# A change to a kernel

A Trainium2 kernel in Tile for eight cores. Each change is traced through the code before it is run; then its result is given, and at the end why.

## The inputs

From the reference program:

~~~python
D_MODEL = 4096
BATCH = 1
SEQ = 256
DEPTH = 1
MIX_WIDTH = 2 * D_MODEL
D_SSM = MIX_WIDTH // 2
SSM_HEADDIM = 64
SSM_HEADS = D_SSM // SSM_HEADDIM
SSM_GROUPS = 8
SSM_HEADS_PER_GROUP = SSM_HEADS // SSM_GROUPS
SSM_STATE = 128
SSM_CHUNK = 128
D_XBC = D_SSM + 2 * SSM_GROUPS * SSM_STATE
D_LRU = MIX_WIDTH - D_SSM
LRU_BLOCK = 256
LRU_HEADS = D_LRU // LRU_BLOCK
LRU_C = 8.0
CONV_WIDTH = 4
NORM_EPS = 1e-5
DEEPNORM_ALPHA = (2.0 * DEPTH) ** 0.25
DEEPNORM_BETA = (8.0 * DEPTH) ** -0.25
SPLIT_SIZES = (D_SSM, D_XBC, SSM_HEADS, D_LRU, D_LRU)
SPLIT_POINTS = tuple(int(v) for v in np.cumsum(SPLIT_SIZES)[:-1])
D_IN_PROJ = sum(SPLIT_SIZES)
kernel_name = "hymba_style_ssd_rglru_deepnorm"
_first_inputs = setup_float32
_narrow_inputs = setup_float32
~~~

The reference program's inputs, by name, type and shape, before any split over the cores:

~~~text
x: bfloat16 [1, 256, 4096]
w_in: bfloat16 [1, 4096, 18496]
ssd_conv_w: bfloat16 [1, 4, 6144]
ssd_conv_b: bfloat16 [1, 6144]
ssd_dt_bias: bfloat16 [1, 64]
ssd_a_log: bfloat16 [1, 64]
ssd_d: bfloat16 [1, 64]
ssd_norm_w: bfloat16 [1, 4096]
lru_conv_w: bfloat16 [1, 4, 4096]
lru_conv_b: bfloat16 [1, 4096]
lru_wa: bfloat16 [1, 16, 256, 256]
lru_ba: bfloat16 [1, 16, 256]
lru_wx: bfloat16 [1, 16, 256, 256]
lru_bx: bfloat16 [1, 16, 256]
lru_lambda: bfloat16 [1, 4096]
w_out: bfloat16 [1, 8192, 4096]
ln_g: bfloat16 [1, 4096]
ln_b: bfloat16 [1, 4096]
~~~

## The kernel

This version passes the check below. Lines that stand in the diff are not repeated here, as marked.

~~~python
import ml_dtypes
import numpy as np
import concourse.bass as bass
import concourse.tile as tile
from concourse import mybir
from concourse.libnrt import PhysicalAddress, get_dma_mask_from_physical, logical_to_physical_core_id
A = mybir.ActivationFunctionType
OP = mybir.AluOpType
BF = mybir.dt.bfloat16
F32 = mybir.dt.float32
ALL = ("core_a", "core_b", "hbm")
ALPHA = 2.0 ** 0.25
EPS = 1e-5
S = 256
KT = 32
GROUPS = [list(range(8))]
def input_shard_spec():
    return {
        "w_out": (None, None, ALL),
        "ssd_dt_bias": (None, ALL),
        "ssd_a_log": (None, ALL),
        "ssd_d": (None, ALL),
        "ssd_norm_w": (None, ALL),
        "lru_conv_w": (None, None, ALL),
        "lru_conv_b": (None, ALL),
        "lru_wa": (None, ALL, None, None),
        "lru_ba": (None, ALL, None),
        "lru_wx": (None, ALL, None, None),
        "lru_bx": (None, ALL, None),
        "lru_lambda": (None, ALL),
        "ln_g": (None, ALL),
        "ln_b": (None, ALL),
    }
def _consts(nc):
    bf = ml_dtypes.bfloat16
    s = np.arange(128)[:, None]
    l = np.arange(256)[None, :]
    strict = (l > s).astype(np.float32)
    causal = (l >= s).astype(np.float32)
    mk = np.concatenate([strict, strict, causal], axis=1)
    sel = np.zeros((24, 8, 128), np.float32)
    for sp in range(3):
        for r in range(8):
            sel[sp * 8 + r, r, :] = 1.0
    e8 = np.zeros((8, 512), np.float32)
    for r in range(8):
        e8[r, r * 64:(r + 1) * 64] = 1.0
    return (
        nc.inline_tensor(np.eye(128).astype(bf), name="c_id"),
        nc.inline_tensor(mk.astype(bf), name="c_mk"),
        nc.inline_tensor(sel.reshape(24, 1024).astype(bf), name="c_sel"),
        nc.inline_tensor(e8.astype(bf), name="c_e8"),
    )
def kernel(tc: tile.TileContext, ins: dict, outs: list) -> None:
    nc = tc.nc
    out = outs[0]
    x = ins["x"]
    w_in = ins["w_in"]
    w_out = ins["w_out"]
    c_id, c_mk, c_sel, c_e8 = _consts(nc)
    with (
        tc.sbuf_pool(name="const", bufs=1) as cp,
        tc.sbuf_pool(name="wst", bufs=13) as wp,
        tc.sbuf_pool(name="work", bufs=1) as kp,
        tc.sbuf_pool(name="rot", bufs=2) as rp,
        tc.psum_pool(name="acc", bufs=4) as pa,
        tc.psum_pool(name="two", bufs=2) as pm,
        tc.psum_pool(name="zg", bufs=2) as pz,
    ):
        ident = cp.tile([128, 128], BF, name="ident")
        nc.scalar.dma_start(out=ident[:], in_=c_id[:, :])
        def bank(name, shape=(128, 512), dt_=F32):
            return pa.tile(list(shape), dt_, name=name, tag="a")
        xT = cp.tile([128, KT, S], BF, name="xT")
        xcs = [None] * 8
        def x_chunk(c):
            t = rp.tile([128, 2, 512], BF, name="xc", tag="xc", bufs=2)
            nc.sync.dma_start(
# ... lines 79 to 84 stand in the diff
            n = 4 // split
            for i in range(split):
                r0 = c * 512 + i * n * 128
                nc.sync.dma_start(
                    out=t[:, i * n:(i + 1) * n, :],
                    in_=w_in[0, r0:r0 + n * 128, bass.ds(pid * 512 + off, 512)].rearrange("(k p) c -> p k c", p=128))
            return t
        def wo_block(b):
            t = wp.tile([128, 4, 512], BF, name="wo", tag="w")
            nc.sync.dma_start(
                out=t[:], in_=w_out[0, b * 512:(b + 1) * 512, :].rearrange("(k p) c -> p k c", p=128))
            return t
        def bc_block(c, k0=0, k1=4, t=None):
            if t is None:
                t = wp.tile([128, 4, 2, 128], BF, name="wbc", tag="wbc", bufs=4)
            for q in range(2):
                nc.sync.dma_start(
                    out=t[:, k0:k1, q, :],
                    in_=w_in[0, c * 512 + k0 * 128:c * 512 + k1 * 128,
                             bass.ds(pid * 128 + (8192 + q * 1024), 128)].rearrange("(k p) c -> p k c", p=128))
            return t
        prow = cp.tile([66, 128], BF, name="prow")
        dcol8 = cp.tile([8, 1], BF, name="dcol8")
        hb = cp.tile([128, 2, 8], BF, name="hb")
        cw, cb_ = ins["ssd_conv_w"], ins["ssd_conv_b"]
        def params_a(pid):
            dma = nc.gpsimd.dma_start
            for k in range(4):
                dma(out=prow[k * 4:(k + 1) * 4, :],
                    in_=cw[0, k, bass.ds(pid * 512, 512)].rearrange("(j c) -> j c", c=128))
            dma(out=prow[16:20, :], in_=cw[0, :, bass.ds(pid * 128 + 4096, 128)])
            dma(out=prow[20:24, :], in_=cw[0, :, bass.ds(pid * 128 + 5120, 128)])
            dma(out=prow[24:28, :], in_=cb_[0, bass.ds(pid * 512, 512)].rearrange("(j c) -> j c", c=128))
            dma(out=prow[28:29, :], in_=cb_[0:1, bass.ds(pid * 128 + 4096, 128)])
            dma(out=prow[29:30, :], in_=cb_[0:1, bass.ds(pid * 128 + 5120, 128)])
        def params_b():
            dma = nc.gpsimd.dma_start
            dma(out=prow[30:34, :], in_=ins["ssd_norm_w"][0, :].rearrange("(j c) -> j c", c=128))
            dma(out=prow[34:50, :], in_=ins["lru_conv_w"][0, :, :].rearrange("k (j c) -> (k j) c", c=128))
            dma(out=prow[50:54, :], in_=ins["lru_conv_b"][0, :].rearrange("(j c) -> j c", c=128))
            dma(out=prow[54:58, :], in_=ins["lru_ba"][0, :, :].rearrange("h (j c) -> (h j) c", c=128))
            dma(out=prow[58:62, :], in_=ins["lru_bx"][0, :, :].rearrange("h (j c) -> (h j) c", c=128))
            dma(out=prow[62:66, :], in_=ins["lru_lambda"][0, :].rearrange("(j c) -> j c", c=128))
            dma(out=dcol8[:], in_=ins["ssd_d"][0, :].unsqueeze(1))
            dma(out=hb[:, 0, :], in_=ins["ssd_dt_bias"][0:1, :].to_broadcast([128, 8]))
            dma(out=hb[:, 1, :], in_=ins["ssd_a_log"][0:1, :].to_broadcast([128, 8]))
        wdt = cp.tile([128, KT, 8], BF, name="wdt")
        sel = cp.tile([24, 1024], BF, name="sel")
        e8 = cp.tile([8, 512], BF, name="e8")
        masks = cp.tile([128, 512 + 256], BF, name="masks")
        mask0 = masks[:, 0:512]
        cmask = masks[:, 512:768]
        lng = cp.tile([128, 2, 512], BF, name="lng")
        xres = cp.tile([128, 2, 512], BF, name="xres")
        wga = cp.tile([128, 2, 2, 256], BF, name="wga")
        wgx = cp.tile([128, 2, 2, 256], BF, name="wgx")
        params_b()
        params_a(nc.gpsimd.partition_id())
        wxs, wls, wbs = [], [], []
        for c in range(8):
            if c == 0:
                t0 = wp.tile([128, 4, 512], BF, name="w", tag="w")
                t1 = wp.tile([128, 4, 512], BF, name="w", tag="w")
                tb = None
                for i in range(2):
                    for t, off in ((t0, 4096), (t1, 10304)):
                        nc.sync.dma_start(
                            out=t[:, 2 * i:2 * i + 2, :],
# ... lines 153 to 160 stand in the diff
                continue
            wxs.append(w_block(c, 4096))
            if c + 1 < 8:
                x_chunk(c + 1)
            wbs.append(bc_block(c))
            wls.append(w_block(c, 10304))
            if c == 3:
                nc.sync.dma_start(
                    out=wdt[:],
                    in_=w_in[0, :, bass.ds(pid * 8 + 10240, 8)].rearrange("(k p) c -> p k c", p=128))
                nc.sync.dma_start(out=e8[:], in_=c_e8[:, :])
            if c == 5:
                nc.sync.dma_start(out=sel[:], in_=c_sel[:, :])
                nc.sync.dma_start(out=masks[:], in_=c_mk[:, :])
        wzs = [w_block(c, 0) for c in range(8)]
        for h in range(2):
            nc.sync.dma_start(out=wga[:, h], in_=ins["lru_wa"][0, h].rearrange("(k p) c -> p k c", p=128))
            nc.sync.dma_start(out=wgx[:, h], in_=ins["lru_wx"][0, h].rearrange("(k p) c -> p k c", p=128))
        wlg = [w_block(c, 14400) for c in range(8)]
        wo_tiles = [wo_block(b) for b in range(16)]
# ... lines 181 to 188 stand in the diff
        ps_dt = bank("psdt")
        ps_lx = [pz.tile([128, 2, 256], F32, name=f"pslx{i}", tag="z") for i in range(2)]
        def transposes(c):
            tp = pm.tile([128, 4, 256], BF, name="tp", tag="m")
# ... lines 193 to 198 stand in the diff
            kt = 4 * c + k
            st, sp = kt == 0, kt == KT - 1
            for j in range(4):
                nc.tensor.matmul(ps_x[j // 2][:, j % 2, :], lhsT=wxs[c][:, k, j * 128:(j + 1) * 128],
                                 rhs=xT[:, kt, :], start=st and j % 2 == 0, stop=sp, skip_group_check=True)
            for q in range(2):
                nc.tensor.matmul(ps_x[2][:, q, :], lhsT=wbs[c][:, k, q, :], rhs=xT[:, kt, :],
                                 start=st and q == 0, stop=sp, skip_group_check=True)
            for j in range(4):
                nc.tensor.matmul(ps_lx[j // 2][:, j % 2, :], lhsT=wls[c][:, k, j * 128:(j + 1) * 128],
                                 rhs=xT[:, kt, :], start=st and j % 2 == 0, stop=sp, skip_group_check=True)
        def projdt(kt):
            for h in range(2):
                nc.tensor.matmul(ps_dt[:, h * 8:(h + 1) * 8], lhsT=xT[:, kt, h * 128:(h + 1) * 128],
                                 rhs=wdt[:, kt, :], start=kt == 0 and h == 0, stop=kt == KT - 1,
                                 skip_group_check=True)
        pcol = cp.tile([128, 66], F32, name="pcol")
        dcol = cp.tile([128, 4], F32, name="dcol")
        def col(i):
            return pcol[:, i:i + 1]
        ea = kp.tile([128, 8], F32, name="ea")
        c8 = cp.tile([128, 4], F32, name="c8")
        transposes(0)
        for c in range(8):
            for k in range(4):
                projA(c, k)
                if k == 1 and c + 1 < 8:
                    transposes(c + 1)
            if c == 4:
                pps = pm.tile([128, 66], BF, name="pps", tag="m")
                nc.tensor.transpose(pps[:], prow[:], ident[0:66, 0:66])
                nc.vector.tensor_copy(pcol[:], pps[:])
                dps = pm.tile([128, 4], F32, name="dps", tag="m")
                for j in range(4):
                    nc.tensor.matmul(dps[:, j:j + 1], lhsT=e8[:, j * 128:(j + 1) * 128], rhs=dcol8[:], start=j == 0,
                                     stop=j == 3, skip_group_check=True)
                nc.vector.tensor_copy(dcol[:], dps[:])
                nc.scalar.activation(ea[:], hb[:, 1, :], A.Exp)
                nc.scalar.activation(c8[:], pcol[:, 62:66], A.Softplus, scale=-1.0)
                nc.vector.tensor_scalar(out=c8[:], in0=c8[:], scalar1=-8.0, scalar2=None, op0=OP.mult)
# ... lines 239 to 467 stand in the diff
~~~

## The check

Each version is built for the chip and then run in the instruction-level simulator with its race detector on. The run must end, and the outputs must be finite and agree with the reference within bounds. A version can fail by a data race, a semaphore race, a deadlock, NaN or inf, wrong values, a read of memory that it has not written, or a refusal by the build. The simulator fills memory that was never written with NaN and refuses most reads of bytes that still belong to an earlier tile. Tile gives a tile its slot at its first write; tiles of one tag take their slots in the order in which the code first writes them, while other ready work may be reordered; a deadlock over slots is found when the kernel is built. The race detector takes semaphore waits and drains, with what follows from them, as order. Queue order serves between TensorE's matmuls and transposes, except in the row-tile case below; on another engine it does not order a compute instruction's write after an earlier compute instruction's read, whatever the distance. It also counts as data races, when nothing orders them, two engines on one PSUM bank and 32-partition quadrant, reads included; two matmuls from different row tiles of one tiling mode into one bank and quadrant; and two Pool instructions in which different Q7 cores both read or both write the same 16 partitions, the cores being counted from each operand's start partition. A wait on an engine's compute instruction covers its earlier compute instructions. Most reads of SBUF or PSUM bytes last written under another tensor's name are refused, padding included.

## Change 1, to the kernel above

~~~diff
--- before.py
+++ after.py
@@ -79,6 +79,7 @@
                 out=t[:], in_=x[0, :, c * 512:(c + 1) * 512].rearrange("(h p) c -> p h c", p=128))
             xcs[c] = t
         x_chunk(0)
+        x_chunk(1)
         pid = nc.sync.partition_id()
         def w_block(c, off, split=1):
             t = wp.tile([128, 4, 512], BF, name="w", tag="w")
@@ -153,8 +154,6 @@
                             in_=w_in[0, i * 256:(i + 1) * 256, bass.ds(pid * 512 + off, 512)].rearrange(
                                 "(k p) c -> p k c", p=128))
                     tb = bc_block(0, 2 * i, 2 * i + 2, tb)
-                    if i == 0:
-                        x_chunk(1)
                 wxs.append(t0)
                 wls.append(t1)
                 wbs.append(tb)
@@ -181,8 +180,15 @@
         nc.sync.dma_start(out=xres[:], in_=x[0, :, bass.ds(pid * 512, 512)].rearrange("(h p) c -> p h c", p=128))
         nc.sync.dma_start(out=lng[:, 0, :], in_=ins["ln_g"][0:1, :].to_broadcast([128, 512]))
         nc.sync.dma_start(out=lng[:, 1, :], in_=ins["ln_b"][0:1, :].to_broadcast([128, 512]))
-        ones = cp.tile([128, 128], BF, name="ones")
+        warm = cp.tile([128, 512], BF, name="warm")
+        nc.vector.memset(warm[:], 0.0)
+        wps = pm.tile([128, 512], F32, name="wps", tag="m")
+        for _ in range(6):
+            nc.tensor.matmul(wps[:], lhsT=warm[:, 0:128], rhs=warm[:], start=True, stop=True, skip_group_check=True)
+        ones = cp.tile([128, 1], BF, name="ones")
         nc.vector.memset(ones[:], 1.0 / 512.0)
+        identf = cp.tile([128, 128], F32, name="identf")
+        nc.gpsimd.tensor_copy(identf[:], ident[:])
         epsc = cp.tile([128, 1], F32, name="epsc")
         nc.vector.memset(epsc[:], EPS)
         ps_x = [pa.tile([128, 2, 256], F32, name=f"psx{i}", tag="a") for i in range(3)]
@@ -193,6 +199,10 @@
             for k in range(4):
                 for h in range(2):
                     nc.tensor.transpose(tp[:, k, h * 128:(h + 1) * 128], xcs[c][:, h, k * 128:(k + 1) * 128], ident[:])
+            if c == 0:
+                for k in range(4):
+                    (nc.vector.tensor_copy if k % 2 == 0 else nc.scalar.copy)(xT[:, k, :], tp[:, k, :])
+                return
             nc.vector.tensor_copy(xT[:, 4 * c:4 * c + 2, :], tp[:, 0:2, :])
             nc.scalar.copy(xT[:, 4 * c + 2:4 * c + 4, :], tp[:, 2:4, :])
         def projA(c, k):
@@ -239,229 +249,259 @@
             if c >= 4:
                 for kt in range(8 * (c - 4), 8 * (c - 3)):
                     projdt(kt)
-        dt = kp.tile([128, 2, 8], F32, name="dt")
-        dtb = kp.tile([128, 2, 8], F32, name="dtb")
-        nc.vector.tensor_tensor(out=dtb[:], in0=ps_dt[:, 0:16].rearrange("p (h r) -> p h r", h=2),
-                                in1=hb[:, 0, :].unsqueeze(1).to_broadcast([128, 2, 8]), op=OP.add)
-        nc.scalar.activation(dt[:], dtb[:], A.Softplus)
-        adt = kp.tile([128, 2, 8], F32, name="adt")
-        nc.vector.scalar_tensor_tensor(out=adt[:], in0=dt[:], scalar=-1.0,
-                                       in1=ea[:].unsqueeze(1).to_broadcast([128, 2, 8]), op0=OP.mult, op1=OP.mult)
-        asp = kp.tile([128, 2, 3, 8], BF, name="asp")
-        res1 = kp.tile([128, 2, 8], F32, name="res1")
-        res2 = kp.tile([128, 2, 8], F32, name="res2")
-        nc.vector.tensor_copy(asp[:, :, 0, :], adt[:])
-        nc.vector.tensor_tensor(out=res1[:], in0=adt[:], in1=asp[:, :, 0, :], op=OP.subtract)
-        nc.vector.tensor_copy(asp[:, :, 1, :], res1[:])
-        nc.vector.tensor_tensor(out=res2[:], in0=res1[:], in1=asp[:, :, 1, :], op=OP.subtract)
-        nc.vector.tensor_copy(asp[:, :, 2, :], res2[:])
-        aps = bank("aps", (24, 256), BF)
-        for h in range(2):
-            nc.tensor.transpose(aps[:, h * 128:(h + 1) * 128], asp[:, h].rearrange("p a b -> p (a b)"), ident[:])
-        adtT = kp.tile([24, 256], BF, name="adtT")
-        nc.vector.tensor_copy(adtT[:], aps[:])
-        cv = kp.tile([128, 6, 256], F32, name="cv", tag="B6")
-        def conv(dst, src, wcol, bcol):
-            nc.scalar.activation(dst, src, A.Identity, scale=wcol(3), bias=bcol)
-            for d in (1, 2, 3):
-                nc.vector.scalar_tensor_tensor(out=dst[:, d:256], in0=src[:, 0:256 - d], scalar=wcol(3 - d),
-                                               in1=dst[:, d:256], op0=OP.mult, op1=OP.add)
-        xbc = kp.tile([128, 6, 256], BF, name="xbc")
-        def xw(j):
-            return (lambda k: col(k * 4 + j)) if j < 4 else (lambda k: col(16 + (j - 4) * 4 + k))
-        for grp in ((4, 5), (0, 1), (2, 3)):
-            for j in grp:
-                conv(cv[:, j, :], ps_x[j // 2][:, j % 2, :], xw(j), col(24 + j))
-            nc.scalar.activation(xbc[:, grp[0]:grp[1] + 1, :], cv[:, grp[0]:grp[1] + 1, :], A.Silu)
-        rawl = kp.tile([128, 4, 256], F32, name="rawl", tag="rawl")
-        for i in range(2):
-            nc.scalar.copy(rawl[:, 2 * i:2 * i + 2, :], ps_lx[i][:])
-        cbp = bank("cbp")
-        nc.tensor.matmul(cbp[:, 0:256], lhsT=xbc[:, 4, 0:128], rhs=xbc[:, 5, :], start=True, stop=True,
-                         skip_group_check=True)
-        nc.tensor.matmul(cbp[:, 256:384], lhsT=xbc[:, 4, 128:256], rhs=xbc[:, 5, 128:256], start=False, stop=True,
-                         skip_group_check=True)
-        cbm = kp.tile([128, 384], BF, name="cbm")
-        nc.vector.tensor_tensor(out=cbm[:, 0:256], in0=cbp[:, 0:256], in1=cmask, op=OP.mult)
-        nc.vector.tensor_tensor(out=cbm[:, 256:384], in0=cbp[:, 256:384], in1=cmask[:, 0:128], op=OP.mult)
-        xtp = pa.tile([128, 2, 512], BF, name="xtp", tag="a")
-        for h in range(2):
-            for j in range(4):
-                nc.tensor.transpose(xtp[:, h, j * 128:(j + 1) * 128], xbc[:, j, h * 128:(h + 1) * 128], ident)
-        xdt = kp.tile([128, 2, 8, 64], BF, name="xdt")
-        for h in range(2):
-            nc.vector.tensor_tensor(out=xdt[:, h], in0=xtp[:, h, :].rearrange("p (r c) -> p r c", r=8),
-                                    in1=dt[:, h, :].unsqueeze(2).to_broadcast([128, 8, 64]), op=OP.mult)
-        e0 = kp.tile([128, 8, 256], BF, name="e0", tag="e0")
-        e1 = kp.tile([128, 8, 128], BF, name="e1", tag="e1")
-        for q in range(4):
-            rps = pa.tile([128, 2, 256], F32, name="rps", tag="a")
+        with tc.manual_schedule(engines={mybir.EngineType.Activation}):
+            dt = kp.tile([128, 2, 8], F32, name="dt")
+            dtb = kp.tile([128, 2, 8], F32, name="dtb")
+            nc.vector.tensor_tensor(out=dtb[:], in0=ps_dt[:, 0:16].rearrange("p (h r) -> p h r", h=2),
+                                    in1=hb[:, 0, :].unsqueeze(1).to_broadcast([128, 2, 8]), op=OP.add)
+            nc.scalar.activation(dt[:], dtb[:], A.Softplus)
+            pre = kp.tile([128, 1], F32, name="pre")
+            nc.scalar.activation(pre[:], epsc[:], A.Silu)
+            adt = kp.tile([128, 2, 8], F32, name="adt")
+            nc.vector.scalar_tensor_tensor(out=adt[:], in0=dt[:], scalar=-1.0,
+                                           in1=ea[:].unsqueeze(1).to_broadcast([128, 2, 8]), op0=OP.mult, op1=OP.mult)
+            asp = kp.tile([128, 2, 3, 8], BF, name="asp")
+            res1 = kp.tile([128, 2, 8], F32, name="res1")
+            res2 = kp.tile([128, 2, 8], F32, name="res2")
+            nc.vector.tensor_copy(asp[:, :, 0, :], adt[:])
+            nc.vector.tensor_tensor(out=res1[:], in0=adt[:], in1=asp[:, :, 0, :], op=OP.subtract)
+            nc.vector.tensor_copy(asp[:, :, 1, :], res1[:])
+            nc.vector.tensor_tensor(out=res2[:], in0=res1[:], in1=asp[:, :, 1, :], op=OP.subtract)
+            nc.vector.tensor_copy(asp[:, :, 2, :], res2[:])
+            aps = bank("aps", (24, 256), BF)
+            for h in range(2):
+                nc.tensor.transpose(aps[:, h * 128:(h + 1) * 128], asp[:, h].rearrange("p a b -> p (a b)"), ident[:])
+            adtT = kp.tile([24, 256], BF, name="adtT")
+            nc.vector.tensor_copy(adtT[:], aps[:])
+            cv = kp.tile([128, 6, 256], F32, name="cv", tag="B6")
+            def conv(dst, src, wcol, bcol):
+                nc.scalar.activation(dst, src, A.Identity, scale=wcol(3), bias=bcol)
+                for d in (1, 2, 3):
+                    nc.vector.scalar_tensor_tensor(out=dst[:, d:256], in0=src[:, 0:256 - d], scalar=wcol(3 - d),
+                                                   in1=dst[:, d:256], op0=OP.mult, op1=OP.add)
+            xbc = kp.tile([128, 6, 256], BF, name="xbc")
+            def xw(j):
+                return (lambda k: col(k * 4 + j)) if j < 4 else (lambda k: col(16 + (j - 4) * 4 + k))
+            for grp in ((4, 5), (0, 1), (2, 3)):
+                for j in grp:
+                    conv(cv[:, j, :], ps_x[j // 2][:, j % 2, :], xw(j), col(24 + j))
+                nc.scalar.activation(xbc[:, grp[0]:grp[1] + 1, :], cv[:, grp[0]:grp[1] + 1, :], A.Silu)
+            rawl = kp.tile([128, 4, 256], F32, name="rawl", tag="rawl")
             for i in range(2):
-                nc.tensor.matmul(rps[:, i, :], lhsT=sel[:, (2 * q + i) * 128:(2 * q + i + 1) * 128], rhs=adtT[:],
-                                 start=i == 0, stop=True, skip_group_check=True)
-            seg0 = rp.tile([128, 512], F32, name="seg0", tag="seg0")
-            nc.vector.tensor_tensor_scan(out=seg0[:], data0=rps[:].rearrange("p a b -> p (a b)"), data1=mask0,
-                                         initial=0.0, op0=OP.add, op1=OP.mult)
-            seg1 = rp.tile([128, 2, 128], F32, name="seg1", tag="seg1")
-            for i in range(2):
-                nc.vector.tensor_tensor_scan(out=seg1[:, i, :], data0=rps[:, i, 128:256], data1=mask0[:, 0:128],
-                                             initial=0.0, op0=OP.add, op1=OP.mult)
-            nc.scalar.activation(e0[:, 2 * q:2 * q + 2, :].rearrange("p a b -> p (a b)"), seg0[:], A.Exp)
-            nc.scalar.activation(e1[:, 2 * q:2 * q + 2, :], seg1[:], A.Exp)
-        m0 = kp.tile([128, 8, 256], BF, name="m0", tag="m0")
-        m1 = kp.tile([128, 8, 128], BF, name="m1")
-        for q in range(4):
-            r2 = slice(2 * q, 2 * q + 2)
-            nc.vector.tensor_tensor(out=m0[:, r2, :], in0=e0[:, r2, :],
-                                    in1=cbm[:, 0:256].unsqueeze(1).to_broadcast([128, 2, 256]), op=OP.mult)
-            nc.vector.tensor_tensor(out=m1[:, r2, :], in0=e1[:, r2, :],
-                                    in1=cbm[:, 256:384].unsqueeze(1).to_broadcast([128, 2, 128]), op=OP.mult)
-        def proj(wts, pool, tag, name):
-            ps = [pool.tile([128, 2, 256], F32, name=f"{name}{i}", tag=tag) for i in range(2)]
-            for c in range(8):
-                for k in range(4):
-                    kt = 4 * c + k
-                    for j in range(4):
-                        nc.tensor.matmul(ps[j // 2][:, j % 2, :], lhsT=wts[c][:, k, j * 128:(j + 1) * 128],
-                                         rhs=xT[:, kt, :], start=kt == 0 and j % 2 == 0, stop=kt == KT - 1,
-                                         skip_group_check=True)
-            return ps
-        ps_z = proj(wzs, pm, "m", "psz")
-        sz = kp.tile([128, 4, 256], F32, name="sz", tag="sz")
-        for i in range(2):
-            nc.scalar.activation(sz[:, 2 * i:2 * i + 2, :], ps_z[i][:], A.Silu)
-        yg = kp.tile([128, 4, 256], F32, name="yg", tag="yg")
-        sq = kp.tile([128, 4, 256], BF, name="sq", tag="sq")
-        for j in range(4):
-            yps = pa.tile([128, 256], F32, name="yps", tag="a")
-            for i in range(2):
-                r = 2 * j + i
-                o = yps[i * 64:(i + 1) * 64, :]
-                nc.tensor.matmul(o, lhsT=xdt[:, 0, r, :], rhs=m0[:, r, :], start=True, stop=False,
-                                 skip_group_check=True)
-                nc.tensor.matmul(o[:, 128:256], lhsT=xdt[:, 1, r, :], rhs=m1[:, r, :], start=False, stop=True,
-                                 skip_group_check=True)
-            nc.vector.scalar_tensor_tensor(out=yg[:, j, :], in0=xbc[:, j, :], scalar=dcol[:, j:j + 1], in1=yps[:],
-                                           op0=OP.mult, op1=OP.add)
-            nc.vector.tensor_tensor(out=yg[:, j, :], in0=yg[:, j, :], in1=sz[:, j, :], op=OP.mult)
-            nc.scalar.activation(sq[:, j, :], yg[:, j, :], A.Square)
-        msp = pa.tile([128, 256], F32, name="msp", tag="a")
-        for j in range(4):
-            nc.tensor.matmul(msp[:], lhsT=ones[:], rhs=sq[:, j, :], start=j == 0, stop=j == 3)
-        std = kp.tile([128, 256], F32, name="std")
-        nc.scalar.activation(std[:], msp[:], A.Ln, bias=epsc[:])
-        rstd = kp.tile([128, 256], F32, name="rstd")
-        nc.scalar.activation(rstd[:], std[:], A.Exp, scale=-0.5)
-        mixs = kp.tile([128, 4, 256], BF, name="mixs", tag="mix")
-        for j in range(4):
-            nc.vector.scalar_tensor_tensor(out=mixs[:, j, :], in0=yg[:, j, :], scalar=col(30 + j), in1=rstd[:],
-                                           op0=OP.mult, op1=OP.mult)
-        ev_s = cp.tile([128, 8, 1024], BF, name="evs")
-        ev_l = cp.tile([128, 8, 1024], BF, name="evl")
-        stg = [cp.tile([128, 8, 2], F32, name=f"stg{h}") for h in range(2)]
-        og = [cp.tile([128, 8, 512], BF, name=f"og{h}") for h in range(2)]
-        for h in range(2):
-            nc.gpsimd.memset(og[h][:], 0.0)
-        with tc.collective(replica_groups=GROUPS, sems=6,
-                           shared_outs=[ev_s[:], ev_l[:], stg[0][:], stg[1][:], og[0][:], og[1][:]]) as cc:
-            def gather(i, dst, src, pattern):
-                inc = cc.remote_dma_broadcast_einops(dst, src, remote_sem=cc.sems[i], repeat=pattern)
-                cc.wait_inc(cc.sems[i], inc, acquire=[dst])
-            gather(0, ev_s[:], mixs[:].rearrange("p a b -> p (a b)"), "R p f -> S p R f")
-            u32 = kp.tile([128, 4, 256], F32, name="u32", tag="B6")
+                nc.scalar.copy(rawl[:, 2 * i:2 * i + 2, :], ps_lx[i][:])
+            u32 = kp.tile([128, 4, 256], F32, name="u32")
             u = kp.tile([128, 4, 256], BF, name="u")
             for j in range(4):
-                conv(u32[:, j, :], rawl[:, j, :], lambda k, j=j: col(34 + k * 4 + j), col(50 + j))
-                nc.scalar.copy(u[:, j, :], u32[:, j, :])
-            gr = kp.tile([128, 4, 256], F32, name="gr")
-            gi = kp.tile([128, 4, 256], F32, name="gi")
-            for (wg, bias0, dst) in ((wga, 54, gr), (wgx, 58, gi)):
-                for h in range(2):
-                    gp = pa.tile([128, 2, 256], F32, name="gp", tag="a")
-                    for jo in range(2):
-                        for ki in range(2):
-                            nc.tensor.matmul(gp[:, jo, :], lhsT=wg[:, h, ki, jo * 128:(jo + 1) * 128],
-                                             rhs=u[:, 2 * h + ki, :], start=jo == 0 and ki == 0, stop=ki == 1,
+                nc.gpsimd.tensor_scalar(out=u32[:, j, :], in0=rawl[:, j, :], scalar1=col(34 + 12 + j),
+                                        scalar2=col(50 + j), op0=OP.mult, op1=OP.add)
+                for d in (1, 2, 3):
+                    nc.gpsimd.scalar_tensor_tensor(out=u32[:, j, d:256], in0=rawl[:, j, 0:256 - d],
+                                                   scalar=col(34 + (3 - d) * 4 + j), in1=u32[:, j, d:256],
+                                                   op0=OP.mult, op1=OP.add)
+                nc.gpsimd.tensor_copy(u[:, j, :], u32[:, j, :])
+            cbp = bank("cbp")
+            nc.tensor.matmul(cbp[:, 0:256], lhsT=xbc[:, 4, 0:128], rhs=xbc[:, 5, :], start=True, stop=True,
+                             skip_group_check=True)
+            nc.tensor.matmul(cbp[:, 256:384], lhsT=xbc[:, 4, 128:256], rhs=xbc[:, 5, 128:256], start=False, stop=True,
+                             skip_group_check=True)
+            cbm = kp.tile([128, 384], BF, name="cbm")
+            nc.vector.tensor_tensor(out=cbm[:, 0:256], in0=cbp[:, 0:256], in1=cmask, op=OP.mult)
+            nc.vector.tensor_tensor(out=cbm[:, 256:384], in0=cbp[:, 256:384], in1=cmask[:, 0:128], op=OP.mult)
+            xtp = pa.tile([128, 2, 512], BF, name="xtp", tag="a")
+            for h in range(2):
+                for j in range(4):
+                    nc.tensor.transpose(xtp[:, h, j * 128:(j + 1) * 128], xbc[:, j, h * 128:(h + 1) * 128], ident)
+            xdt = kp.tile([128, 2, 8, 64], BF, name="xdt")
+            for h in range(2):
+                nc.vector.tensor_tensor(out=xdt[:, h], in0=xtp[:, h, :].rearrange("p (r c) -> p r c", r=8),
+                                        in1=dt[:, h, :].unsqueeze(2).to_broadcast([128, 8, 64]), op=OP.mult)
+            e0 = kp.tile([128, 8, 256], BF, name="e0", tag="e0")
+            e1 = kp.tile([128, 8, 128], BF, name="e1", tag="e1")
+            for q in range(4):
+                rps = pa.tile([128, 2, 256], F32, name="rps", tag="a")
+                for i in range(2):
+                    nc.tensor.matmul(rps[:, i, :], lhsT=sel[:, (2 * q + i) * 128:(2 * q + i + 1) * 128], rhs=adtT[:],
+                                     start=i == 0, stop=True, skip_group_check=True)
+                seg0 = rp.tile([128, 512], F32, name="seg0", tag="seg0")
+                nc.vector.tensor_tensor_scan(out=seg0[:], data0=rps[:].rearrange("p a b -> p (a b)"), data1=mask0,
+                                             initial=0.0, op0=OP.add, op1=OP.mult)
+                seg1 = rp.tile([128, 2, 128], F32, name="seg1", tag="seg1")
+                for i in range(2):
+                    nc.vector.tensor_tensor_scan(out=seg1[:, i, :], data0=rps[:, i, 128:256], data1=mask0[:, 0:128],
+                                                 initial=0.0, op0=OP.add, op1=OP.mult)
+                nc.scalar.activation(e0[:, 2 * q:2 * q + 2, :].rearrange("p a b -> p (a b)"), seg0[:], A.Exp)
+                nc.scalar.activation(e1[:, 2 * q:2 * q + 2, :], seg1[:], A.Exp)
+            m0 = kp.tile([128, 8, 256], BF, name="m0", tag="m0")
+            m1 = kp.tile([128, 8, 128], BF, name="m1")
+            for q in range(4):
+                r2 = slice(2 * q, 2 * q + 2)
+                nc.vector.tensor_tensor(out=m0[:, r2, :], in0=e0[:, r2, :],
+                                        in1=cbm[:, 0:256].unsqueeze(1).to_broadcast([128, 2, 256]), op=OP.mult)
+                nc.vector.tensor_tensor(out=m1[:, r2, :], in0=e1[:, r2, :],
+                                        in1=cbm[:, 256:384].unsqueeze(1).to_broadcast([128, 2, 128]), op=OP.mult)
+            def proj(wts, pool, tag, name):
+                ps = [pool.tile([128, 2, 256], F32, name=f"{name}{i}", tag=tag) for i in range(2)]
+                for c in range(8):
+                    for k in range(4):
+                        kt = 4 * c + k
+                        for j in range(4):
+                            nc.tensor.matmul(ps[j // 2][:, j % 2, :], lhsT=wts[c][:, k, j * 128:(j + 1) * 128],
+                                             rhs=xT[:, kt, :], start=kt == 0 and j % 2 == 0, stop=kt == KT - 1,
                                              skip_group_check=True)
-                    for jo in range(2):
-                        nc.scalar.activation(dst[:, 2 * h + jo, :], gp[:, jo, :], A.Sigmoid,
-                                             bias=col(bias0 + 2 * h + jo))
-            ps_lg = proj(wlg, pz, "z", "pslg")
-            aa = gr
-            th = kp.tile([128, 4, 256], F32, name="th", tag="e0")
+                return ps
+            ps_z = proj(wzs, pm, "m", "psz")
+            sz = kp.tile([128, 4, 256], F32, name="sz", tag="sz")
+            for i in range(2):
+                nc.scalar.activation(sz[:, 2 * i:2 * i + 2, :], ps_z[i][:], A.Silu)
+            yg = kp.tile([128, 4, 256], F32, name="yg", tag="yg")
+            sq = kp.tile([128, 4, 256], BF, name="sq", tag="sq")
             for j in range(4):
-                nc.scalar.activation(th[:, j, :], gr[:, j, :], A.Tanh, scale=c8[:, j:j + 1])
-                nc.scalar.activation(aa[:, j, :], gr[:, j, :], A.Exp, scale=c8[:, j:j + 1])
-            q1 = kp.tile([128, 4, 256], F32, name="q1", tag="m0")
-            nc.scalar.activation(q1[:], aa[:], A.Square)
-            nc.vector.scalar_tensor_tensor(out=th[:], in0=q1[:], scalar=1.0, in1=th[:], op0=OP.add, op1=OP.mult)
-            nc.scalar.activation(th[:], th[:], A.Sqrt, scale=-1.0)
-            nc.vector.tensor_tensor(out=gi[:], in0=gi[:], in1=u32[:], op=OP.mult)
-            nc.vector.tensor_tensor(out=th[:], in0=th[:], in1=gi[:], op=OP.mult)
-            hh = kp.tile([128, 4, 256], F32, name="hh", tag="yg")
+                yps = pa.tile([128, 256], F32, name="yps", tag="a")
+                for i in range(2):
+                    r = 2 * j + i
+                    o = yps[i * 64:(i + 1) * 64, :]
+                    nc.tensor.matmul(o, lhsT=xdt[:, 0, r, :], rhs=m0[:, r, :], start=True, stop=False,
+                                     skip_group_check=True)
+                    nc.tensor.matmul(o[:, 128:256], lhsT=xdt[:, 1, r, :], rhs=m1[:, r, :], start=False, stop=True,
+                                     skip_group_check=True)
+                nc.vector.scalar_tensor_tensor(out=yg[:, j, :], in0=xbc[:, j, :], scalar=dcol[:, j:j + 1], in1=yps[:],
+                                               op0=OP.mult, op1=OP.add)
+                nc.vector.tensor_tensor(out=yg[:, j, :], in0=yg[:, j, :], in1=sz[:, j, :], op=OP.mult)
+                nc.scalar.activation(sq[:, j, :], yg[:, j, :], A.Square)
+            msp = pa.tile([128, 2], F32, name="msp", tag="a")
+            for h in range(2):
+                for j in range(4):
+                    nc.tensor.matmul(msp[:, h:h + 1], lhsT=sq[:, j, h * 128:(h + 1) * 128], rhs=ones[:],
+                                     start=h == 0 and j == 0, stop=j == 3, skip_group_check=True)
+            rstd = kp.tile([128, 2], F32, name="rstd")
+            nc.gpsimd.tensor_scalar(out=rstd[:], in0=msp[:], scalar1=EPS, scalar2=-0.5, op0=OP.add, op1=OP.pow)
+            rsb = pa.tile([128, 256], F32, name="rsb", tag="a")
+            for h in range(2):
+                nc.tensor.matmul(rsb[:, h * 128:(h + 1) * 128], lhsT=rstd[:, h:h + 1].to_broadcast([128, 128]),
+                                 rhs=identf[:], start=h == 0, stop=True, skip_group_check=True)
+            mixs = kp.tile([128, 4, 256], BF, name="mixs", tag="mix")
             for j in range(4):
-                nc.vector.tensor_tensor_scan(out=hh[:, j, :], data0=aa[:, j, :], data1=th[:, j, :], initial=0.0,
-                                             op0=OP.mult, op1=OP.add)
-            slg = kp.tile([128, 4, 256], F32, name="slg", tag="sz")
-            mixl = kp.tile([128, 4, 256], BF, name="mixl", tag="mix")
-            for i in range(2):
-                nc.scalar.activation(slg[:, 2 * i:2 * i + 2, :], ps_lg[i][:], A.Silu)
-                nc.vector.tensor_tensor(out=mixl[:, 2 * i:2 * i + 2, :], in0=slg[:, 2 * i:2 * i + 2, :],
-                                        in1=hh[:, 2 * i:2 * i + 2, :], op=OP.mult)
-            gather(1, ev_l[:], mixl[:].rearrange("p a b -> p (a b)"), "R p f -> S p R f")
-            segs = [(0, 0, 512), (1, 0, 256), (1, 256, 512)]
-            ps_o = [pm.tile([128, 512], F32, name="pso0", tag="m"), pm.tile([128, 256], F32, name="pso1", tag="m"),
-                    bank("pso2", (128, 256))]
-            def omm(sg, ev, half, R, j):
-                h, c0, c1 = segs[sg]
-                nc.tensor.matmul(ps_o[sg][:], lhsT=ev[:, R, j * 256 + h * 128:j * 256 + h * 128 + 128],
-                                 rhs=wo_tiles[half * 8 + R][:, j, c0:c1], start=half == 0 and R == 0 and j == 0,
-                                 stop=half == 1 and R == 7 and j == 3, skip_group_check=True)
-            for R in range(8):
+                nc.vector.scalar_tensor_tensor(out=mixs[:, j, :], in0=yg[:, j, :], scalar=col(30 + j), in1=rsb[:],
+                                               op0=OP.mult, op1=OP.mult)
+            ev_s = cp.tile([128, 8, 1024], BF, name="evs")
+            ev_l = cp.tile([128, 8, 1024], BF, name="evl")
+            stg = [cp.tile([128, 8, 2], F32, name=f"stg{h}") for h in range(2)]
+            og = [cp.tile([128, 8, wd], BF, name=f"og{h}") for h, wd in enumerate((512, 256, 256))]
+            for h in range(3):
+                nc.gpsimd.memset(og[h][:], 0.0)
+            with tc.collective(replica_groups=GROUPS, sems=7,
+                               shared_outs=[ev_s[:], ev_l[:], stg[0][:], stg[1][:], og[0][:], og[1][:], og[2][:]]) as cc:
+                def gather(i, dst, src, pattern):
+                    inc = cc.remote_dma_broadcast_einops(dst, src, remote_sem=cc.sems[i], repeat=pattern)
+                    cc.wait_inc(cc.sems[i], inc, acquire=[dst])
+                gather(0, ev_s[:], mixs[:].rearrange("p a b -> p (a b)"), "R p f -> S p R f")
+                gr = kp.tile([128, 4, 256], F32, name="gr")
+                gi = kp.tile([128, 4, 256], F32, name="gi")
+                for (wg, bias0, dst) in ((wga, 54, gr), (wgx, 58, gi)):
+                    for h in range(2):
+                        gp = pa.tile([128, 2, 256], F32, name="gp", tag="a")
+                        for jo in range(2):
+                            for ki in range(2):
+                                nc.tensor.matmul(gp[:, jo, :], lhsT=wg[:, h, ki, jo * 128:(jo + 1) * 128],
+                                                 rhs=u[:, 2 * h + ki, :], start=jo == 0 and ki == 0, stop=ki == 1,
+                                                 skip_group_check=True)
+                        for jo in range(2):
+                            nc.scalar.activation(dst[:, 2 * h + jo, :], gp[:, jo, :], A.Sigmoid,
+                                                 bias=col(bias0 + 2 * h + jo))
+                ps_lg = proj(wlg, pz, "z", "pslg")
+                aa = gr
+                th = kp.tile([128, 4, 256], F32, name="th", tag="e0")
                 for j in range(4):
-                    for sg in range(3):
-                        omm(sg, ev_s, 0, R, j)
-            def send_to_rank0(h, src):
-                for arm in tc.SwitchCoreId([mybir.EngineType.Pool], n=512):
-                    r = arm.logical % 8
-                    node = arm.node_id_4
-                    phys = [logical_to_physical_core_id(arm.logical - r + i, node) for i in range(8)]
-                    masks_ = [get_dma_mask_from_physical(p, phys[0]) for p in phys]
-                    to = PhysicalAddress.from_phys(phys[0], node)
-                    cc.remote_dma(og[h][:, r, :], src, remote_sem=cc.sems[4 + h], pid=to.pnc, routing_id=to.rid,
-                                  dma_engine_mask=masks_[r])
-                    if r == 0:
-                        cc.wait_inc(cc.sems[4 + h], sum(bin(m).count("1") for m in masks_), acquire=[og[h][:]])
-            for h in range(2):
-                res = kp.tile([128, 512], F32, name=f"res_{h}", tag=("e1", "sq")[h])
-                mine = [sg for sg in range(3) if segs[sg][0] == h]
-                bs = kp.tile([128, len(mine), 6], F32, name=f"bs{h}")
-                for n, sg in enumerate(mine):
-                    _, c0, c1 = segs[sg]
-                    for R in range(8):
-                        for j in range(4):
-                            omm(sg, ev_l, 1, R, j)
-                    nc.vector.scalar_tensor_tensor(out=res[:, c0:c1], in0=xres[:, h, c0:c1], scalar=ALPHA,
-                                                   in1=ps_o[sg][:], op0=OP.mult, op1=OP.add)
-                    nc.vector.bn_stats(out=bs[:, n, :], in_=res[:, c0:c1])
-                mv = kp.tile([128, 2], F32, name=f"mv{h}")
-                nc.vector.bn_aggr(out=mv[:], in_=bs[:])
-                nc.vector.scalar_tensor_tensor(out=mv[:, 1:2], in0=mv[:, 0:1], scalar=mv[:, 0:1], in1=mv[:, 1:2],
-                                               op0=OP.mult, op1=OP.add)
-                gather(2 + h, stg[h][:], mv[:], "R p f -> S p R f")
-                gst = kp.tile([128, 2], F32, name=f"gst{h}")
-                nc.vector.tensor_reduce(out=gst[:], in_=stg[h][:].rearrange("p r t -> p t r"),
-                                        axis=mybir.AxisListType.X, op=OP.add)
-                nc.vector.tensor_scalar(out=gst[:], in0=gst[:], scalar1=0.125, scalar2=None, op0=OP.mult)
-                va = kp.tile([128, 2], F32, name=f"va{h}")
-                nc.vector.scalar_tensor_tensor(out=va[:, 0:1], in0=gst[:, 0:1], scalar=gst[:, 0:1], in1=gst[:, 1:2],
-                                               op0=OP.mult, op1=OP.subtract)
-                nc.scalar.activation(va[:, 1:2], va[:, 0:1], A.Sqrt, scale=-1.0, bias=epsc[:])
-                nc.vector.scalar_tensor_tensor(out=res[:], in0=res[:], scalar=gst[:, 0:1], in1=lng[:, 0, :],
-                                               op0=OP.subtract, op1=OP.mult)
-                nc.vector.reciprocal(va[:, 1:2], va[:, 1:2])
-                ob = kp.tile([128, 512], BF, name=f"ob{h}")
-                nc.vector.scalar_tensor_tensor(out=ob[:], in0=res[:], scalar=va[:, 1:2], in1=lng[:, 1, :],
-                                               op0=OP.mult, op1=OP.add)
-                send_to_rank0(h, ob[:])
-                nc.sync.dma_start(out=out[0, h * 128:(h + 1) * 128, :], in_=og[h][:].rearrange("p r c -> p (r c)"))
+                    nc.scalar.activation(th[:, j, :], gr[:, j, :], A.Tanh, scale=c8[:, j:j + 1])
+                for j in range(4):
+                    nc.scalar.activation(aa[:, j, :], gr[:, j, :], A.Exp, scale=c8[:, j:j + 1])
+                q1 = kp.tile([128, 4, 256], F32, name="q1", tag="m0")
+                hh = kp.tile([128, 4, 256], F32, name="hh", tag="yg")
+                for i in range(2):
+                    p2 = slice(2 * i, 2 * i + 2)
+                    nc.scalar.activation(q1[:, p2, :], aa[:, p2, :], A.Square)
+                    nc.vector.scalar_tensor_tensor(out=th[:, p2, :], in0=q1[:, p2, :], scalar=1.0, in1=th[:, p2, :],
+                                                   op0=OP.add, op1=OP.mult)
+                    nc.vector.tensor_tensor(out=gi[:, p2, :], in0=gi[:, p2, :], in1=u32[:, p2, :], op=OP.mult)
+                for i in range(2):
+                    p2 = slice(2 * i, 2 * i + 2)
+                    nc.scalar.activation(th[:, p2, :], th[:, p2, :], A.Sqrt, scale=-1.0)
+                    nc.vector.tensor_tensor(out=th[:, p2, :], in0=th[:, p2, :], in1=gi[:, p2, :], op=OP.mult)
+                    for j in range(2 * i, 2 * i + 2):
+                        nc.vector.tensor_tensor_scan(out=hh[:, j, :], data0=aa[:, j, :], data1=th[:, j, :],
+                                                     initial=0.0, op0=OP.mult, op1=OP.add)
+                slg = kp.tile([128, 4, 256], F32, name="slg", tag="sz")
+                mixl = kp.tile([128, 4, 256], BF, name="mixl", tag="mix")
+                for i in range(2):
+                    nc.scalar.activation(slg[:, 2 * i:2 * i + 2, :], ps_lg[i][:], A.Silu)
+                    nc.vector.tensor_tensor(out=mixl[:, 2 * i:2 * i + 2, :], in0=slg[:, 2 * i:2 * i + 2, :],
+                                            in1=hh[:, 2 * i:2 * i + 2, :], op=OP.mult)
+                gather(1, ev_l[:], mixl[:].rearrange("p a b -> p (a b)"), "R p f -> S p R f")
+                segs = [(0, 0, 512), (1, 0, 256), (1, 256, 512)]
+                ps_o = [pm.tile([128, 512], F32, name="pso0", tag="m"), pm.tile([128, 256], F32, name="pso1", tag="m"),
+                        bank("pso2", (128, 256))]
+                def omm(sg, ev, half, R, j):
+                    h, c0, c1 = segs[sg]
+                    nc.tensor.matmul(ps_o[sg][:], lhsT=ev[:, R, j * 256 + h * 128:j * 256 + h * 128 + 128],
+                                     rhs=wo_tiles[half * 8 + R][:, j, c0:c1], start=half == 0 and R == 0 and j == 0,
+                                     stop=half == 1 and R == 7 and j == 3, skip_group_check=True)
+                BOTH = 4
+                for R in range(8):
+                    for j in range(4):
+                        for sg in range(3 if R < BOTH else 1):
+                            omm(sg, ev_s, 0, R, j)
+                def send_to_rank0(sem, dst, src):
+                    for arm in tc.SwitchCoreId([mybir.EngineType.Pool], n=512):
+                        r = arm.logical % 8
+                        node = arm.node_id_4
+                        phys = [logical_to_physical_core_id(arm.logical - r + i, node) for i in range(8)]
+                        masks_ = [get_dma_mask_from_physical(p, phys[0]) for p in phys]
+                        to = PhysicalAddress.from_phys(phys[0], node)
+                        cc.remote_dma(dst[:, r, :], src, remote_sem=cc.sems[sem], pid=to.pnc, routing_id=to.rid,
+                                      dma_engine_mask=masks_[r])
+                        if r == 0:
+                            cc.wait_inc(cc.sems[sem], sum(bin(m).count("1") for m in masks_), acquire=[dst])
+                with tc.manual_schedule(engines={mybir.EngineType.DVE, mybir.EngineType.Pool}):
+                    for h in range(2):
+                        res = kp.tile([128, 512], F32, name=f"res_{h}", tag=("e1", "sq")[h])
+                        mine = [sg for sg in range(3) if segs[sg][0] == h]
+                        bs = kp.tile([128, len(mine), 6], F32, name=f"bs{h}")
+                        if h == 1:
+                            for R in range(BOTH, 8):
+                                for j in range(4):
+                                    for sg in mine:
+                                        omm(sg, ev_s, 0, R, j)
+                        for n, sg in enumerate(mine):
+                            _, c0, c1 = segs[sg]
+                            for R in range(8):
+                                for j in range(4):
+                                    omm(sg, ev_l, 1, R, j)
+                            nc.vector.scalar_tensor_tensor(out=res[:, c0:c1], in0=xres[:, h, c0:c1], scalar=ALPHA,
+                                                           in1=ps_o[sg][:], op0=OP.mult, op1=OP.add)
+                            nc.vector.bn_stats(out=bs[:, n, :], in_=res[:, c0:c1])
+                        mv = kp.tile([128, 2], F32, name=f"mv{h}")
+                        nc.vector.bn_aggr(out=mv[:], in_=bs[:])
+                        nc.vector.scalar_tensor_tensor(out=mv[:, 1:2], in0=mv[:, 0:1], scalar=mv[:, 0:1],
+                                                       in1=mv[:, 1:2], op0=OP.mult, op1=OP.add)
+                        gather(2 + h, stg[h][:], mv[:], "R p f -> S p R f")
+                        gst = kp.tile([128, 2], F32, name=f"gst{h}")
+                        nc.vector.tensor_reduce(out=gst[:], in_=stg[h][:].rearrange("p r t -> p t r"),
+                                                axis=mybir.AxisListType.X, op=OP.add)
+                        nc.vector.tensor_scalar(out=gst[:], in0=gst[:], scalar1=0.125, scalar2=None, op0=OP.mult)
+                        va = kp.tile([128, 2], F32, name=f"va{h}")
+                        nc.vector.scalar_tensor_tensor(out=va[:, 0:1], in0=gst[:, 0:1], scalar=gst[:, 0:1],
+                                                       in1=gst[:, 1:2], op0=OP.mult, op1=OP.subtract)
+                        nc.scalar.activation(va[:, 1:2], va[:, 0:1], A.Sqrt, scale=-1.0, bias=epsc[:])
+                        pieces = [(0, 512)] if h == 0 else [(0, 256), (256, 512)]
+                        for n, (c0, c1) in enumerate(pieces):
+                            nc.vector.scalar_tensor_tensor(out=res[:, c0:c1], in0=res[:, c0:c1], scalar=gst[:, 0:1],
+                                                           in1=lng[:, 0, c0:c1], op0=OP.subtract, op1=OP.mult)
+                            if n == 0:
+                                nc.vector.reciprocal(va[:, 1:2], va[:, 1:2])
+                            ob = kp.tile([128, c1 - c0], BF, name=f"ob{h}{n}")
+                            nc.vector.scalar_tensor_tensor(out=ob[:], in0=res[:, c0:c1], scalar=va[:, 1:2],
+                                                           in1=lng[:, 1, c0:c1], op0=OP.mult, op1=OP.add)
+                            send_to_rank0(4 + h + n, og[h + n][:], ob[:])
+                            nc.sync.dma_start(
+                                out=out[0, h * 128:(h + 1) * 128, :].rearrange("p (r c) -> p r c", r=8)[:, :, c0:c1],
+                                in_=og[h + n][:])
~~~

### Trace

1. The hunks in order.
 - a) `x_chunk(1)` moves from inside the c == 0 loads to directly after `x_chunk(0)` (tag "xc", 2 slots).
 - b) `warm` [128,512] BF and `wps` (pool `pm`, tag "m", one bank) feed six warm-up matmuls. `ones` shrinks to [128,1]. `identf` [128,128] F32 is written by Pool.
 - c) `transposes(0)` copies in four pieces.
 - d) The tail is wrapped in `manual_schedule` for Activation; `pre` is a Silu of `epsc`.
 - e) The LRU conv moves to Pool, and `u32` leaves tag "B6".
 - f) `msp` becomes [128,2], `rstd` [128,2] is written by Pool, and `rsb` [128,256] is a new tile of tag "a".
 - g) `og` becomes three tiles and the collective takes 7 semaphores.
 - h) Tanh, Exp and Sqrt are regrouped by halves.
 - i) The first output half is split at `BOTH = 4`. The end runs under a manual schedule of DVE and Pool, with sends in pieces.

2. Loads: does the earlier `x_chunk(1)` overrun a slot? Chunk 0 and chunk 1 are the first two tiles of "xc" with `bufs=2`. Chunk 2 is requested at c = 1, as before the change. Two slots suffice for the first two, and chunk 2 takes slot 0 once `transposes(0)` has read it.

3. Warm-up: `warm` is fully written by `nc.vector.memset(warm[:], 0.0)` before the matmuls read it. The output is 512 fp32 = 2048 bytes, exactly one bank. Each matmul has `start=True`, and nothing reads `wps`. The next tiles of "m" are `tp` for chunks 0 and 1, with two slots. `tp` holds 4·256 BF = 2048 bytes, one bank, and the slot of `wps` is freed after its last matmul.
 `identf` is copied by Pool from `ident`; both are in SBUF, and `ident` comes from a DMA. That operand pair is legal.

4. `transposes(0)`: k = 0 and 2 go to VectorE, 1 and 3 to ScalarE, covering `xT[:, 0..3]`, which are the four tiles of chunk 0. Both engines read one bank. Tile serializes same-bank accesses of two engines within a tensor, so no PSUM conflict arises.

5. Space, in bytes per partition, counting small tiles as multiples of 32.
 - const: xT 16384, evs and evl 32768, og 8192+4096+4096 = 16384, lng/xres/wga/wgx 8192, sel 2048, masks 1536, e8 1024, warm 1024, wdt 512, identf 512, ident and prow 512, small ones 608. Sum 81504.
 - wst: 13·4096 + 4·2048 = 61440.
 - rot: xc 4096, seg0 4096, seg1 2048 = 10240.
 - work: cv 6144, xbc 3072, rawl 4096, u32 4096, u 2048, cbm 768, xdt 2048, e0 4096, e1 2048, m0 4096, m1 2048, sz 4096, yg 4096, sq 2048, mix 2048, gr and gi 8192, adtT 512, ob 1024+512+512, small ones 800. Sum 58400.
 - Total 211584. The Trainium skill's SBUF page gives about 208 KiB usable, that is 212992. It fits by about 1,200 on the printed tiles.

6. LRU conv on Pool: `in0=rawl[:, j, :]`, `scalar1=col(34 + 12 + j)` and `col(50 + j)` are all SBUF; `pcol` is an SBUF copy. Row 34 + k·4 + j with k = 3 gives 46 + j, matching the old `wcol(3)`. For d = 1, 2, 3 the taps are k = 2, 1, 0, as before. `rawl` is filled by `nc.scalar.copy` from `ps_lx` before Pool reads it, so Pool does not touch PSUM here. Each in-place write at offset d reads `in1` at the same offset. These operands close.

7. The norm: `msp = pa.tile([128, 2], F32, name="msp", tag="a")` comes from `tc.psum_pool(name="acc", bufs=4)`, so it lies in PSUM. The eight matmuls write column h from `sq[:, j, h*128:...]`, K = 128, M = 128, N = 1. Only the first has `start`, so column 1's first matmul finds its bit clear and overwrites. The sums are means of squares at weight 1/512. The values are as intended.

8. The reader of `msp` is `nc.gpsimd.tensor_scalar(out=rstd[:], in0=msp[:], scalar1=EPS, scalar2=-0.5, op0=OP.add, op1=OP.pow)`. Is there an SBUF copy between? `msp` is named at its allocation, in the matmul output and here; no `tensor_copy` or ScalarE copy intervenes. The old version read it with `nc.scalar.activation(std[:], msp[:], A.Ln, ...)`, on an engine that has a PSUM port.
 Here Pool is named explicitly, so no automatic engine choice can route around it. The Trainium skill's PSUM page states that GpSimd cannot read or write PSUM at all, and that any GpSimd op with a PSUM operand fails the compiler back end's verifier. This instruction is emitted unconditionally, once per core. The operand is illegal.

9. Behind it: `rsb` multiplies `rstd[:, h:h+1]` broadcast by `identf`, both F32, giving rstd of column n on every partition, 256 fp32 in one bank. `mixs` reads `rsb` as one PSUM input on VectorE. The algebra matches the old `rstd`.

10. Collective: gathers use sems 0 to 3. Sends use 4 + h + n, that is 4 for h = 0, then 5 and 6. Seven are declared. `og[h + n]` runs over 0, 1, 2 with widths 512, 256, 256, matching `ob`. All three are memset.

11. Output split: for R < 4 all three segments run; for R = 4..7 only segment 0. Then h = 1 runs `BOTH..7` for segments 1 and 2 ahead of `ev_l`. Each segment gets 32 + 32 matmuls, with `start` at R = 0, j = 0 and `stop` at R = 7, j = 3 of half 1. No term is lost. Each `ps_o` tile has a bank of its own.

12. Activation order: `dt`, `pre`, convs, copies, Exp, Silu, Square, Sigmoid, Tanh, Exp, Square, Sqrt, Silu, and last the Sqrt of `va`. Tanh for all j reads `gr` before the Exps overwrite `aa = gr`. Each takes inputs produced by earlier code, so the printed order shows no cycle.

13. Weighing: the arithmetic, bank counts, semaphore indices and space all hold on the printed lines. The one fault is the Pool read of `msp` in PSUM, which is certain on every schedule and is met while the kernel is built, before any simulation. The forecast is a refusal by the build.

Verdict before the run: the build refuses it (chance of passing: 3 in 100).

### Result

The version was refused by the build.

~~~text
ValueError: I-871: Engine Pool is invalid for TensorScalarPtr instruction. Must be DVE. A scalar_tensor_tensor runs only on the Vector engine (DVE), and the compiler refuses the program. Use nc.vector.scalar_tensor_tensor
~~~

## Trying a fix

The message names no tile. It says that a `TensorScalarPtr` on Pool is a `scalar_tensor_tensor`, which only VectorE runs. The only printed one on Pool is the LRU tap `nc.gpsimd.scalar_tensor_tensor(out=u32[:, j, d:256], ...)`, emitted 3 times for each of 4 blocks, 12 in all. The change set it off by moving the conv to Pool; step 6 tested where the operands lie, not the instruction's engine. A repair must split each tap into a Pool multiply by `col(...)` and a Pool `tensor_tensor` add, which keeps the conv off VectorE. The product needs storage: tag "B6" is free once the last Silu has read `cv`, ahead of the `rawl` copies. Step 8's Pool read of `msp` in PSUM is a second illegal line; a VectorE copy to SBUF mends it.

~~~diff
--- before.py
+++ after.py
@@ -292,11 +292,13 @@
             u32 = kp.tile([128, 4, 256], F32, name="u32")
             u = kp.tile([128, 4, 256], BF, name="u")
+            tap = kp.tile([128, 4, 256], F32, name="tap", tag="B6")
             for j in range(4):
                 nc.gpsimd.tensor_scalar(out=u32[:, j, :], in0=rawl[:, j, :], scalar1=col(34 + 12 + j),
                                         scalar2=col(50 + j), op0=OP.mult, op1=OP.add)
                 for d in (1, 2, 3):
-                    nc.gpsimd.scalar_tensor_tensor(out=u32[:, j, d:256], in0=rawl[:, j, 0:256 - d],
-                                                   scalar=col(34 + (3 - d) * 4 + j), in1=u32[:, j, d:256],
-                                                   op0=OP.mult, op1=OP.add)
+                    nc.gpsimd.tensor_scalar(out=tap[:, j, d:256], in0=rawl[:, j, 0:256 - d],
+                                            scalar1=col(34 + (3 - d) * 4 + j), scalar2=None, op0=OP.mult)
+                    nc.gpsimd.tensor_tensor(out=u32[:, j, d:256], in0=u32[:, j, d:256], in1=tap[:, j, d:256],
+                                            op=OP.add)
                 nc.gpsimd.tensor_copy(u[:, j, :], u32[:, j, :])
             cbp = bank("cbp")
@@ -375,5 +377,7 @@
                                      start=h == 0 and j == 0, stop=j == 3, skip_group_check=True)
             rstd = kp.tile([128, 2], F32, name="rstd")
-            nc.gpsimd.tensor_scalar(out=rstd[:], in0=msp[:], scalar1=EPS, scalar2=-0.5, op0=OP.add, op1=OP.pow)
+            ms = kp.tile([128, 2], F32, name="ms")
+            nc.vector.tensor_copy(ms[:], msp[:])
+            nc.gpsimd.tensor_scalar(out=rstd[:], in0=ms[:], scalar1=EPS, scalar2=-0.5, op0=OP.add, op1=OP.pow)
             rsb = pa.tile([128, 256], F32, name="rsb", tag="a")
             for h in range(2):
~~~

No `scalar_tensor_tensor` and no PSUM operand remains on Pool in the printed lines. `tap` takes 4096 of the 6144 bytes of "B6", and each read covers bytes just written. `ms` adds 32 bytes, leaving about 1,200 by step 5. The open risks are a further build rule on Pool, for the pointer scalars or `OP.pow`, and the untested broadcast fp32 matmul into `rsb`. They weigh less than the two faults closed, so a pass is more likely than not. Chance of passing: 72 in 100.

The patched version was refused by the build.

~~~text
AssertionError: tensor_scalar on nc.gpsimd: op0=add and op1=pow must each be one of bypass, add, subtract, mult, max, min, is_equal, is_gt, is_ge, is_le, is_lt, the Pool engine's TENSOR_SCALAR op set (neuron-cc: NCC_IXCG966 "Instruction engine check failed (Pool)"; a bit-vector op pair is a Vector-engine-only form there, NCC_IBIR766). not_equal and the bit-vector ops run on nc.vector.tensor_scalar; divide, pow, mod and abs_max on neither engine's tensor_scalar
~~~

### A second try, on top of the first

The first fault is gone: the message no longer names `TensorScalarPtr`, and the tap lines, which come earlier in the code and use only mult and add, are not what it objects to. A fault that the first one hid now shows. It names `op0=add` and `op1=pow`, which stand together only in the `rstd` instruction brought by the change. Moving its input to SBUF cured the operand but left the operation: pow is in neither Pool's nor VectorE's `tensor_scalar` set, so another engine for that call would not help. A repair must form (msp + EPS) to the power -0.5 otherwise. ScalarE can read PSUM, and the starting kernel formed the same value there by `A.Ln` with `bias=epsc[:]`, then `A.Exp` with `scale=-0.5`. Applied to the change's [128, 2] columns, this keeps the narrow norm and `rsb`, and needs no copy `ms`.

~~~diff
--- before.py
+++ after.py
@@ -377,7 +377,7 @@
                                      start=h == 0 and j == 0, stop=j == 3, skip_group_check=True)
             rstd = kp.tile([128, 2], F32, name="rstd")
-            ms = kp.tile([128, 2], F32, name="ms")
-            nc.vector.tensor_copy(ms[:], msp[:])
-            nc.gpsimd.tensor_scalar(out=rstd[:], in0=ms[:], scalar1=EPS, scalar2=-0.5, op0=OP.add, op1=OP.pow)
+            std = kp.tile([128, 2], F32, name="std")
+            nc.scalar.activation(std[:], msp[:], A.Ln, bias=epsc[:])
+            nc.scalar.activation(rstd[:], std[:], A.Exp, scale=-0.5)
             rsb = pa.tile([128, 256], F32, name="rsb", tag="a")
             for h in range(2):
~~~

No pow remains in the printed lines, and both activations were in the passing kernel. In the manual ScalarE order they follow the four Squares that feed `msp` and precede the Sigmoids, so no wait points backwards. `std` takes the 32 bytes of `ms`, so about 1,200 stay free. The remaining risk is a third hidden fault: the fp32 matmul with a broadcast `rstd` column, or the manual order at the end, which neither run reached. Chance of passing: 77 in 100.

The patched version passed the check.

The pass confirms the split taps and the `A.Ln`, `A.Exp` pair on [128, 2] together; no run tested `tap`, the broadcast `rstd` matmul or the end's manual order alone, and the patched version was not run on a chip. The patch cures the illegal instructions. The order that it adds beyond the data's is on ScalarE, whose Sigmoids and later activations now stand behind the Ln and Exp of `msp`. It gives up forming `rstd` on Pool: ScalarE takes two activations in its manual order, and Pool gets 12 more instructions for the taps and loses the one for `rstd`. The first try says that a repair must split each tap; that holds only if the conv is to stay on Pool, since the message itself offers `nc.vector.scalar_tensor_tensor`.

## Why change 1 failed

Two rules about what an engine may run decide the case, and both come from the build's messages. A `scalar_tensor_tensor` belongs to VectorE alone, and pow is in neither Pool's nor VectorE's `tensor_scalar` set. Before the change the taps ran in `conv` on `nc.vector`, and the norm used ScalarE's Ln and Exp, so neither rule was touched.

Pointer scalars on Pool were not the objection: `tensor_scalar` with `col(...)` stays there in the patched version, which passes.

A third fault is an illegal operand: Pool reads `msp`, and the Trainium skill's PSUM page bars GpSimd from PSUM. No message reports it. The first try had already moved that input to SBUF when the pow refusal came, so the operation was at fault apart from the operand.

On a chip. The build refuses this version, so no program exists and nothing reaches a chip.

The trace in hindsight. The forecast of a refusal was right, but for a cause that no message gave: step 8 decided it on Pool's read of `msp`. Step 6 stops short at "These operands close", which is true of the operands: memory, columns and offsets were tested, not whether Pool may run the instruction. Step 8 looks at the operand and passes over `op1=OP.pow`, which is refused with an SBUF input too. Step 13 is false: "The one fault is the Pool read of `msp` in PSUM"; there are three, and the 12 convolution taps stand earlier in the code. Step 1h is false in part: Tanh and Exp become two loops over all four j, and only the Square and Sqrt work goes by halves. Step 8's fault is real by the PSUM page, but no run shows its message; the patched version lacks it. Step 5's 211584 bytes recounts correctly. The refusal left semaphores, scheduling and space open; the patched version's pass bears on them as a whole, with `std` and `tap` in it.

To carry over. When a change moves work to Pool, check for each instruction that Pool may run that instruction at all (`scalar_tensor_tensor` may not), that its operations are in that engine's set (pow is not in `tensor_scalar`'s), and that no operand lies in PSUM; after finding one illegal instruction, finish the list.
